# A change to a kernel

A Trainium2 kernel in Tile. Each change is traced through the code before it is run; then its result is given, and at the end why.

## The inputs

From the reference program:

~~~python
D_MODEL = 2048
BATCH = 1
SEQ = 256
DEPTH = 2
CHUNK = 64
Q_BLOCK = 128
HEAD_DIM = 128
EPS = 1e-6
A_HEADS = 6
A_DIM = A_HEADS * HEAD_DIM
B_HEADS = 6
B_Q_LORA = 512
B_KV_LORA = 256
B_NOPE = 128
B_ROPE = 64
B_V = 128
B_DIM = B_HEADS * B_V
ROPE_THETA = 10000.0
C_HEADS = 4
C_QK = 64
C_V = 2 * C_QK
C_DIM = C_HEADS * C_V
REL_BUCKETS = 32
REL_MAX_DIST = 128
D_MIX = A_DIM + B_DIM + C_DIM
IN_SIZES = (A_DIM, A_DIM, A_DIM, A_HEADS, A_DIM,
            B_Q_LORA, B_KV_LORA, B_ROPE, B_DIM,
            2 * C_HEADS * C_QK, 2 * C_HEADS * C_QK, C_DIM, C_DIM)
IN_OFFSETS = tuple(int(v) for v in np.cumsum(IN_SIZES)[:-1])
N_IN = int(sum(IN_SIZES))
DEPTH_2 = 1
HEAD_DIM_2 = 64
D_MIX_2 = D_MODEL
N_HEADS_A = (D_MIX_2 // 2) // HEAD_DIM_2
N_KV_A = N_HEADS_A // 4
WINDOW = 128
N_PREV_A = WINDOW // CHUNK
N_HEADS_B = (D_MIX_2 // 2) // HEAD_DIM_2
N_PREV_B = 8
REL_CLIP = 128
N_REL = 2 * REL_CLIP + 1
DA_Q = N_HEADS_A * HEAD_DIM_2
DA_KV = N_KV_A * HEAD_DIM_2
def setup_inputs(seed=0):
    out = dict(first_inputs(seed))
    for name, value in second_inputs(seed + 1).items():
        if name != "x":
            out[name + "_2"] = value
    return out
def setup_inputs(seed=0):
    import zlib
    import numpy as np
    out = dict(_drawn_inputs(seed))
    spreads = {}
    factors = {'norm_g': 3.295,
     'mla_q_norm_g': 8.0,
     'mla_kv_norm_g': 8.0,
     'lambda_q1': 4.225,
     'lambda_q2': 3.047,
     'lambda_k2': 3.991,
     'diff_subln_g': 7.998,
     'g_mix_2': 7.823,
     'sinks_a_2': 4.769,
     'rel_bias_b_2': 2.917,
     'g_out_a_2': 7.029,
     'g_out_b_2': 8.0,
     'g_ffn_2': 5.356,
     'b_router_group_2': 8.0,
     'b_router_expert_2': 6.731,
     'g_final_2': 8.435,
     'b_ada_final_2': 2.886}
    for name, (base, spread) in spreads.items():
        noise = np.random.default_rng([zlib.crc32(name.encode()), seed]).standard_normal(out[name].shape)
        drawn = base * np.exp(spread * noise) if base else spread * noise
        out[name] = __import__('jax').numpy.asarray(drawn.astype(out[name].dtype))
    for name, factor in factors.items():
        out[name] = (out[name] * factor).astype(out[name].dtype)
    return out
~~~

## The kernel

This version passes the check below. Parts that the changes do not touch are left out, as marked.

~~~python
import math
from contextlib import ExitStack, nullcontext
import numpy as np
import concourse.bass as bass
import concourse.tile as tile
from concourse import mybir
from concourse.bass import ds
F32 = mybir.dt.float32
F32R = mybir.dt.float32r
BF16 = mybir.dt.bfloat16
I32 = mybir.dt.int32
AF = mybir.ActivationFunctionType
OP = mybir.AluOpType
AX = mybir.AxisListType
PSUM = bass.MemoryType.PSUM
DRAM = bass.MemoryType.DRAM
P = 128
D = 2048
KT = 16
S = 256
N_IN = 6726
EPS = 1e-6
# ... lines 23 to 29 stand in the diff
    nf = np.maximum(n, 1).astype(np.float32)
    large = 8 + (np.log(nf / np.float32(8)) / np.float32(math.log(16.0)) * np.float32(8)).astype(np.int32)
    large = np.minimum(large, 15)
    return (rel > 0).astype(np.int32) * 16 + np.where(n < 8, n, large)
def make_consts():
    parts = {}
    parts["ident"] = np.eye(P, dtype=np.float32)
    r = np.arange(P)
    perm = np.zeros((P, P), np.float32)
    perm[r, r ^ 32] = 1.0
    parts["perm"] = perm
    pos = np.arange(S, dtype=np.float32)
    inv = np.power(np.float32(10000.0), -np.arange(32, dtype=np.float32) / np.float32(32)).astype(np.float32)
# ... lines 43 to 54 left out
    parts["iota"] = np.tile(1.0 + np.arange(CAP, dtype=np.float32)[None, :], (P, 1))
# ... lines 56 to 67 left out
    order = ["ident", "perm", "cosT", "sinT", "tri", "causal", "chunk", "t5", "relb0", "relb1", "relb2",
# ... lines 69 to 76 left out
CONST, COLS = make_consts()
def tile_kernel(tc, a, out, dbg=None):
    nc = tc.nc
    es = ExitStack()
    V = nc.vector
    A = nc.scalar
    G = nc.gpsimd
    T = nc.tensor
    cp = es.enter_context(tc.tile_pool(name="cp", bufs=1))
    big = es.enter_context(tc.tile_pool(name="big", bufs=1))
    wk = es.enter_context(tc.tile_pool(name="wk", bufs=2))
    sm = es.enter_context(tc.tile_pool(name="sm", bufs=4))
    pa = es.enter_context(tc.tile_pool(name="pa", bufs=2, space=PSUM))
    pss = es.enter_context(tc.tile_pool(name="pss", bufs=2, space=PSUM))
# ... lines 91 to 93 left out
        if dbg is not None and name in dbg:
            nc.sync.dma_start(dbg[name], ap)
    def rawt(shape, name):
        return big.tile(shape, F32, tag="raw", bufs=8, name=name)
    def pslot(shape, dt, name):
        return big.tile(shape, dt, tag="p", bufs=7, name=name)
    def small(n, name):
        return sm.tile([P, n], F32, tag=f"s{n}", name=name)
    cnt = [0]
    def uid(s):
        cnt[0] += 1
        return f"{s}{cnt[0]}"
# ... lines 106 to 109 left out
    def consts(names, extra=0):
        n = sum(COLS[nm][1] for nm in names)
        t = big.tile([P, n + extra], F32, tag="kk", bufs=1, name=uid("kk"))
        c0 = COLS[names[0]][0]
        nc.sync.dma_start(t[:, 0:n], a["const"][:, c0 : c0 + n])
        r, o = [], 0
        for nm in names:
            w = COLS[nm][1]
            r.append(t[:, o : o + w])
            o += w
        return r + ([t[:, o:]] if extra else [])
    x = big.tile([P, 2, D], F32, name="xres")
# ... lines 122 to 125 left out
    ident = cp.tile([P, P], F32, name="ident")
    nc.scalar.dma_start(ident, a["const"][:, 0:P])
    ones = cp.tile([P, P], F32, name="ones")
    V.memset(ones, 1.0)
    units = cp.tile([P, 32], BF16, name="units")
    u32 = wk.tile([P, 32], F32, tag="m", bufs=3, name="u32")
    V.tensor_reduce(u32, ident.rearrange("p (g c) -> p c g", c=32), axis=AX.X, op=OP.add)
    V.tensor_copy(units, u32)
    mhalf = cp.tile([P, 1], F32, name="mhalf")
    V.memset(mhalf, -0.5)
    pc = {}
    def pcols(group, name, queue):
        rows = wk.tile([P, P], F32, tag="stage", bufs=3, name="rows_" + name)
# ... lines 139 to 146 left out
        t = cp.tile([P, n_all], F32, name=name)
        ps = pt.tile([P, 512], F32, tag="tp", name="ps_" + name)
        T.transpose(ps[:, :n_all], rows[:n_all, :], ident[:n_all, :n_all])
# ... lines 150 to 158 left out
    def lambdas():
        lt = wk.tile([P, 4, 2, 64], F32, tag="stage", bufs=3, name="lam")
        for i, nm in enumerate(("lambda_q1", "lambda_k1", "lambda_q2", "lambda_k2")):
# ... lines 162 to 164 left out
        for i in (1, 2):
            lq, lk = lt[:, 2 * i - 2], lt[:, 2 * i - 1]
            V.tensor_mul(lq, lq, lk)
            ls = cp.tile([P, 2], F32, name=f"ls{i}")
# ... lines 169 to 171 left out
        nlam = cp.tile([P, 2], F32, name="nlam")
# ... lines 173 to 176 left out
    def toeplitz(lhs, rows, oh, name):
        ps = pt.tile([P, 512], F32, tag="tp", name=f"ps_{name}")
        for i, (l_, o_) in enumerate(zip(lhs, oh)):
            T.matmul(ps[:rows, :384], l_, o_, start=i == 0, stop=i == len(lhs) - 1)
        row = wk.tile([P, 384], F32, tag="stage", bufs=3, name=f"row_{name}")
# ... lines 182 to 185 left out
    def bands(t, h0, queue, name):
        bias = pslot([P, 4, 384], F32, name)
        for dst, c0, n in ((bias[:, :, 128:384], 0, 256), (bias[:, :, 0:128], 128, 128)):
            for i in range(4):
                queue.dma_start(dst[:, i], bass.AP(tensor=t.tensor, offset=t[h0 + i, 0, 127 + c0].offset,
                                                   ap=[[368, 8], [383, 16], [1, n]]))
        for c0 in (64, 320):
            G.memset(bias[0:64, :, c0 : c0 + 64], NEG)
        return bias
    def t5_table():
        oh = wk.tile([32, 384], F32, tag="stage", bufs=3, name="oh5")
# ... lines 197 to 201 left out
    def rel_table():
        rbs = wk.tile([16, 257], F32, tag="stage", bufs=3, name="rbs")
# ... lines 204 to 207 left out
        ps = pt.tile([P, 512], F32, tag="tp", name="rbT")
        for b, n in ((0, P), (1, P), (2, 1)):
            T.transpose(ps[:n, 16 * b : 16 * b + 16], rbs[:, P * b : P * b + n], ident[:16, :16])
# ... lines 211 to 217 left out
    def wsplit(view, name, n):
        t = big.tile([P, 2, 2, 512], F32R, tag="hl", bufs=3, name=name)
# ... lines 220 to 226 left out
    def mm(acc, started, w, xk, ops, last):
        for op in ops:
            kind, c, m, b, o = op[:5]
            for j, (u, v) in enumerate(PASS):
                st = b not in started
                started.add(b)
                if kind == "T":
                    T.matmul(acc[:m, b, o : o + 256], w[:, u, c : c + m], xk[v], start=st, stop=last and j == 2,
                             skip_group_check=True)
                else:
                    tb = op[5]
                    T.matmul(acc[:, b, o : o + m], xk[v][:, P * tb : P * tb + P], w[:, u, c : c + m], start=st,
                             stop=last and j == 2, skip_group_check=True)
    def accum(name=None):
        return pa.tile([P, 2, 512], F32, tag="acc", name=name or uid("acc"))
    def proj(w, n0, n, xT, ops, qs=(0, 1, 2, 3), acc=None, started=None, final=True, k0=0, splitter=None, pre=None, mid=None, by_op=False):
        acc = accum() if acc is None else acc
        started = set() if started is None else started
        for q in qs:
            raws = [wload(w, k0 + 4 * q + 2 * hf, 2, n0, n, uid("raw")) for hf in range(2)]
# ... lines 247 to 250 left out
            for hf in range(2):
                hl = (splitter or wsplit)(raws[hf], uid("hl"), n)
                hls.append(hl)
                if end and by_op:
                    continue
                for kk in range(2):
                    mm(acc, started, hl[:, :, kk, :], [xT[q][:, v, 2 * hf + kk, :] for v in range(2)], ops,
# ... lines 258 to 268 left out
    def rstd_of_sum(ss, n):
        t = small(2, uid("var"))
        V.tensor_scalar(t, ss, 1.0 / n, EPS, op0=OP.mult, op1=OP.add)
        r = sm.tile([P, 2], F32, tag="rstd", name=uid("rstd"))
        rpow(r, t)
        return r
    def rstd_of(ssq, n):
        t = small(2, uid("var"))
        V.tensor_reduce(t, ssq, axis=AX.X, op=OP.add)
        V.tensor_scalar(t, t, 1.0 / n, EPS, op0=OP.mult, op1=OP.add)
        r = sm.tile([P, 2], F32, tag="rstd", name=uid("rstd"))
        rpow(r, t)
        return r
    def bcast_T(r):
        ps = pt.tile([P, 512], F32, tag="tp", name=uid("bc"))
        for tb in range(2):
            d = wk.tile([P, P], F32, tag="m", bufs=3, name=uid("diag"))
            V.tensor_scalar_mul(d, ident, r[:, tb : tb + 1])
            T.matmul(ps[:, P * tb : P * tb + P], ones, d, start=tb == 0, stop=tb == 1, skip_group_check=True)
# ... lines 288 to 290 left out
    def xTtile(name):
        return big.tile([P, 2, 4, S], F32R, tag="xm", bufs=7, name=name)
    def square(xs, acc, eng):
        j = wk.tile([P, 512], F32, tag="stage", bufs=3, name=uid("sq"))
        if eng is A:
            A.activation(j, xs, AF.Square, accum_out=acc)
        else:
            V.scalar_tensor_tensor(j, xs, 1.0, xs, op0=OP.mult, op1=OP.mult, accum_out=acc)
    def square_strip(ssq, s):
        for tb in range(2):
            square(x[:, tb, 512 * s : 512 * s + 512], ssq[:, tb, s : s + 1], V if tb else A)
    def transpose_strip(q, gname, g0):
        t = xTtile(uid("xT"))
        for j2 in range(2):
            ps = pt.tile([P, 2, S], F32, tag="tp", name=uid("xt"))
            for j in range(2):
                k = 4 * q + 2 * j2 + j
                for tb in range(2):
                    T.transpose(ps[:, j, P * tb : P * tb + P], x[:, tb, P * k : P * k + P], ident)
# ... lines 310 to 316 left out
    def silu_T(dst, ps, rbc, nb):
        gh = wk.tile([P, 2, S], F32, tag="stage", bufs=3, name=uid("gh"))
        V.scalar_tensor_tensor(gh[:, :nb], ps, 0.5, rbc.unsqueeze(1).to_broadcast([P, nb, S]), op0=OP.mult, op1=OP.mult)
        th = wk.tile([P, 2, S], F32, tag="stage", bufs=3, name=uid("th"))
        A.activation(th[:, :nb], gh[:, :nb], AF.Tanh)
        V.scalar_tensor_tensor(dst, th[:, :nb], 1.0, gh[:, :nb], op0=OP.add, op1=OP.mult)
    def evac_T(dst, ps, rbc, nb, p=P):
        V.tensor_mul(dst, ps, rbc[:p].unsqueeze(1).to_broadcast([p, nb, S]))
    def scores(terms):
        ps = pss.tile([P, 512], F32, tag="s", name=uid("s"))
# ... lines 327 to 332 left out
    def scores_pair(pair):
        pss_ = [pss.tile([P, 512], F32, tag="s", name=uid("s")) for _ in pair]
        for b, c0, n in ((0, 0, 128), (1, 128, 256)):
            for i in range(len(pair[0])):
                for ps, terms in zip(pss_, pair):
                    q_, k_ = terms[i]
                    T.matmul(ps[:, c0 : c0 + n], q_(b), k_[:, 0:n], start=b + i == 0, stop=i == len(terms) - 1,
                             skip_group_check=True)
# ... lines 341 to 344 left out
    def softmax(t, scale, sink=None):
        mn = small(2, uid("mn"))
        for b, c0, c1 in QB:
            V.tensor_reduce(mn[:, b : b + 1], t[:, c0:c1], axis=AX.X, op=OP.min)
        se = small(2, uid("se"))
        for b, c0, c1 in QB:
            A.activation(t[:, c0:c1], t[:, c0:c1], AF.Exp, bias=mn[:, b : b + 1], scale=-1.0,
                         accum_out=se[:, b : b + 1])
# ... lines 353 to 356 left out
        for b, c0, c1 in QB:
            A.activation(t[:, c0:c1], t[:, c0:c1], AF.Copy, scale=r[:, b : b + 1])
    def transpose_P(t):
        ps = pt.tile([P, 512], F32, tag="tp", name=uid("pT"))
        for i in range(3):
            T.transpose(ps[:, P * i : P * i + P], t[:, P * i : P * i + P], ident)
        pT = wk.tile([P, 384], F32, tag="pT", bufs=2, name=uid("pTs"))
# ... lines 364 to 371 left out
        return big.tile([P, 2, 4, S], F32R, tag="xm", bufs=7, name=name)
# ... lines 373 to 401 left out
        A.activation(cth, cc, AF.Tanh, scale=0.5)
        V.scalar_tensor_tensor(cth, cth, 1.0, cc, op0=OP.add, op1=OP.mult)
# ... lines 404 to 408 left out
        rows = wk.tile([32, P], F32, tag="stage", bufs=3, name=uid("mrow"))
        nc.gpsimd.dma_start(rows, modd[v0 : v0 + 2, :].rearrange("v (k p) -> (v k) p", p=P))
        ps = pt.tile([P, 512], F32, tag="tp", name=uid("mcol"))
# ... lines 412 to 418 left out
        rows = wk.tile([12, 512], F32, tag="stage", bufs=3, name=uid("mquad"))
        nc.gpsimd.dma_start(rows[0:8, :], modd[v0 : v0 + 2, :].rearrange("v (m c) -> (v m) c", m=4))
        nc.gpsimd.dma_start(rows[8:12, :], a[gname][0].rearrange("(m c) -> m c", m=4))
        ps = pt.tile([P, 512], F32, tag="tp", name=uid("mqc"))
# ... lines 423 to 428 left out
    def ada_gen():
        for v in (1, 0, 2, 4, 3, 5, 7, 6):
            w, n0 = (a["w_ada_2"][0], D * v) if v < 6 else (a["w_ada_final_2"], D * (v - 6))
            acc = wk.tile([P, D], F32, tag="ada", bufs=1, name=uid("ada"))
            for k in range(KT):
                ck = cact[:, k : k + 1]
                for h in range(2):
                    raw = rawt([P, 1024], uid("raw"))
# ... lines 437 to 445 left out
            for s in range(4):
                T.matmul(ps[32 * s : 32 * s + 32, :], ones[:, 0:32], acc[:, 512 * s : 512 * s + 512], start=True, stop=True,
                         skip_group_check=True)
            row = wk.tile([P, 512], F32, tag="stage", bufs=3, name=uid("arow"))
# ... lines 450 to 468 left out
        while v is None or v not in ada_done:
# ... lines 470 to 473 left out
    def layer(l, xT, ssq):
# ... lines 475 to 480 left out
        def latent(w0, nb, extra, **kw):
# ... lines 482 to 484 left out
            def spl(view, name, n):
                hl = wsplit(view, name, n)
# ... lines 487 to 495 left out
        def latent_rstd(t, nb):
            ps = pt.tile([P, 512], F32, tag="tp", name=uid("lss"))
            for i in range(nb):
                sq = wk.tile([P, S], F32, tag="m", bufs=3, name=uid("lsq"))
# ... lines 500 to 512 left out
        acc = latent(3078, 4, False)
# ... lines 514 to 516 left out
        acc, started = accum(), set()
# ... lines 518 to 542 left out
        def uq():
            qn = pslot([P, 6, S], F32, uid("qn"))
            for u in range(3):
                acc = accum()
                started = set()
                for hf in range(2):
                    hl = big.tile([P, 2, 2, 512], F32R, tag="hl", bufs=3, name=uid("hl"))
                    raw = wload(a["w_uq"][l], 2 * hf, 2, 384 * u, 384, uid("raw"))
                    v4 = raw.rearrange("p k (h c) -> p k h c", h=2)
# ... lines 552 to 565 left out
        def ukv():
            kn = pslot([P, 6, S], F32, uid("kn"))
            vb = pslot([P, 2, 768], F32, uid("vb"))
            for u in range(3):
                raw = wload(a["w_ukv"][l], 0, 2, 512 * u, 512, uid("raw"))
                hl = wsplit(raw, uid("hl"), 512)
# ... lines 572 to 610 left out
        for h in range(6):
# ... lines 612 to 619 left out
            pT = transpose_P(t)
# ... lines 621 to 625 left out
        acc = proj(w_in, 1536, 512, xT, nb_ops(0, 512))
        for tb in range(2):
            A.activation(va[:, tb, 0:512], acc[:, tb, :], AF.Copy, scale=rstd[:, tb : tb + 1])
        acc = proj(w_in, 2048, 262, xT, nb_ops(0, 262))
        bf = cst["bf"][:, 6 * l : 6 * l + 6]
        lf = sm.tile([P, 2, 6], F32, tag="lf", bufs=2, name=uid("lf"))
        for tb in range(2):
# ... lines 633 to 636 left out
        A.activation(fe, fe, AF.Exp, scale=-1.0)
        A.activation(fe, fe, AF.Ln, bias=1.0)
        V.scalar_tensor_tensor(lf, lf, 0.0, fe, op0=OP.min, op1=OP.subtract)
# ... lines 640 to 655 left out
        for h in range(6):
# ... lines 657 to 661 left out
            pT = transpose_P(t)
# ... lines 663 to 680 left out
        acc = proj(w_in, 5702, 512, xT, nb_ops(0, 512))
        for tb in range(2):
# ... lines 683 to 689 left out
        acc = proj(w_in, 6214, 512, xT, nb_ops(0, 512))
        for tb in range(2):
            gh = wk.tile([P, 512], F32, tag="stage", bufs=3, name=uid("gh"))
            A.activation(gh, acc[:, tb, :], AF.Copy, scale=rh[:, tb : tb + 1])
            th = wk.tile([P, 512], F32, tag="stage", bufs=3, name=uid("th"))
# ... lines 695 to 700 left out
        for h in range(4):
            ts_, rs = [], []
            halves = [slice(64 * i, 64 * i + 64) for i in range(2)]
            for ps in scores_pair([[(qsl(cqh[z, h, :]), ckh[z, h, :])] for z in halves]):
# ... lines 705 to 707 left out
                ts_.append(t)
# ... lines 709 to 712 left out
            for b, c0, c1 in QB:
                V.scalar_tensor_tensor(t1[:, c0:c1], t1[:, c0:c1], r1[:, b : b + 1], t2[:, c0:c1], op0=OP.mult, op1=OP.add)
            pT = transpose_P(t1)
            o = pt.tile([P, 512], F32, tag="tp", name=uid("oc"))
            vh = [vc[:, b, P * h : P * h + P] for b in range(2)]
            T.matmul(o[:, 0:P], pT[:, 0:128], vh[0], start=True, stop=True, skip_group_check=True)
            T.matmul(o[:, P:S], pT[:, 128:256], vh[0], start=False, stop=False, skip_group_check=True)
            T.matmul(o[:, P:S], pT[:, 256:384], vh[1], start=False, stop=True, skip_group_check=True)
            ssq = small(2, uid("css"))
            j = wk.tile([P, S], F32, tag="m", bufs=3, name=uid("cj"))
            for tb in range(2):
                A.activation(j[:, P * tb : P * tb + P], o[:, P * tb : P * tb + P], AF.Square, accum_out=ssq[:, tb : tb + 1])
            r = rstd_of(ssq.unsqueeze(2), P)
# ... lines 726 to 730 left out
            for tb in range(2):
                T.transpose(ps[:, P * tb : P * tb + P], m[:, P * tb : P * tb + P], ident)
            split(mT[3][:, 0, h, :], mT[3][:, 1, h, :], ps[:, :S])
            tick(2 * HEAD)
        ssq = sm.tile([P, 2, 4], F32, tag="ssq", name=uid("ssq"))
# ... lines 736 to 741 left out
        def fin(s):
            if l == 1:
                gf = wk.tile([P, 512], F32, tag="stage", bufs=3, name=uid("gf"))
                nc.sync.dma_start(gf, a["final_norm_g"][512 * s : 512 * s + 512].unsqueeze(0).to_broadcast([P, 512]))
            with tc.high_priority():
                for tb in range(2):
                    xs = x[:, tb, 512 * s : 512 * s + 512]
                    V.tensor_add(xs, accs[s][:, tb, :], xs)
                    square(xs, ssq[:, tb, s : s + 1], V if l == 1 and s == 3 and tb else A)
                    if l == 1:
                        V.tensor_mul(xs, xs, gf)
                        square(xs, ssq1[:, tb, s : s + 1], V if tb else A)
            if l == 0:
                nxT.append(transpose_strip(s, "norm_g", 16))
        ssq1 = sm.tile([P, 2, 4], F32, tag="ssq", name=uid("ssq"))
# ... lines 757 to 771 left out
    V.scalar_tensor_tensor(A1, A1, 1.0, cols("g_mix_2", KT), op0=OP.add, op1=OP.mult)
    with tc.high_priority():
        vs = []
        for ss in (ssq, ssq1):
            t = small(2, uid("rr_s"))
            V.tensor_reduce(t, ss, axis=AX.X, op=OP.add)
            vs.append(t)
        V.tensor_scalar(vs[0], vs[0], 1.0 / D, EPS, op0=OP.mult, op1=OP.add)
        t = small(2, "rr_t")
        V.tensor_scalar_mul(t, vs[0], EPS)
        chain = V.scalar_tensor_tensor(t, vs[1], 1.0 / D, t, op0=OP.mult, op1=OP.add)
        rr = sm.tile([P, 2], F32, tag="rstd", name="rr")
        rpow(rr, t)
        rstd = sm.tile([P, 2], F32, tag="rstd", name="rstd")
# ... lines 786 to 788 left out
    for q in range(4):
        t = xTtile(uid("hT"))
        for j2 in range(2):
            ps = pt.tile([P, 2, S], F32, tag="tp", name=uid("ht"))
            for j in range(2):
                k = 4 * q + 2 * j2 + j
                for tb in range(2):
                    T.transpose(ps[:, j, P * tb : P * tb + P], x[:, tb, P * k : P * k + P], ident)
# ... lines 797 to 804 left out
        hT.append(t)
    for tb in range(2):
# ... lines 807 to 809 left out
    def qsplit(view, name, n):
        t = big.tile([P, 2, 2, 512], F32R, tag="hl", bufs=3, name=name)
# ... lines 812 to 816 left out
    absm, iota, down, rest = consts(["absm", "iota", "down32"], KT * 36 + 324)
    wr = rest[:, 0 : KT * 36].rearrange("p (k n) -> p k n", k=KT)
    sink, nsink, br = rest[:, 576:592], rest[:, 592:608], rest[:, 608:644]
    strib, onesb = [rest[:, c : c + 64].bitcast(BF16) for c in (644, 708)]
    stri = wk.tile([P, P], F32, tag="stage", bufs=3, name="stri")
# ... lines 822 to 828 left out
    def put_pair(mts, k, o, gname, sqacc):
# ... lines 830 to 833 left out
        sq = wk.tile([P, S], F32, tag="m", bufs=3, name=uid("osq"))
        A.activation(sq, o[:, :S], AF.Square)
        G.tensor_tensor(sqacc, sqacc, sq, op=OP.add)
    def out_rstd(sqacc):
        ps = pt.tile([P, 512], F32, tag="tp", name=uid("os"))
        for tb in range(2):
            T.matmul(ps[:, tb : tb + 1], sqacc[:, P * tb : P * tb + P], ones[:, 0:1], start=tb == 0, stop=tb == 1,
                     skip_group_check=True)
        return rstd_of_sum(ps[:, 0:2], 1024)
    def pv_pair(pTs, vs):
        o = pt.tile([P, 512], F32, tag="tp", name=uid("op"))
        for i in range(2):
            half = slice(64 * i, 64 * i + 64)
            T.matmul(o[half, :S], vs[i][0], pTs[i][:, 0:256], start=True, stop=False, skip_group_check=True)
            T.matmul(o[half, P:S], vs[i][1], pTs[i][:, 256:384], start=False, stop=True, skip_group_check=True)
# ... lines 849 to 855 left out
    def b_pair(jp, mts, qb, kb, vb, sq, bias):
        pTs = []
        halves = [slice(64 * i, 64 * i + 64) for i in range(2)]
        for i, ps in enumerate(scores_pair([[(qsl(qb[z, jp % 4, :]), kb[z, jp % 4, :])] for z in halves])):
# ... lines 860 to 863 left out
            pTs.append(transpose_P(t))
        c = 64 * (2 * jp % 8)
        vs = [[vb[:, tb, c + 64 * i : c + 64 * i + 64] for tb in range(2)] for i in range(2)]
        put_pair(mts, jp, pv_pair(pTs, vs), "g_out_b_2", sq)
        tick(PAIR)
    def a_pair(jp, mts, qa, ka, va, sq):
        g = jp // 2
        half = slice(64 * (g % 2), 64 * (g % 2) + 64)
        pTs = []
        for i in range(2):
# ... lines 874 to 879 left out
            for b, c0, c1 in QB:
                V.tensor_reduce(mn[:, b : b + 1], t[:, c0:c1], axis=AX.X, op=OP.min)
            V.tensor_scalar(mn, mn, sc, nsink[:, h : h + 1], op0=OP.mult, op1=OP.min)
            se = small(2, uid("se"))
            for b, c0, c1 in QB:
                A.activation(t[:, c0:c1], t[:, c0:c1], AF.Exp, bias=mn[:, b : b + 1], scale=-sc,
                             accum_out=se[:, b : b + 1])
# ... lines 887 to 892 left out
            pTs.append(transpose_P(t))
        vh = [va[:, tb, 64 * g : 64 * g + 64] for tb in range(2)]
        put_pair(mts, jp, pv_pair(pTs, [vh, vh]), "g_out_a_2", sq)
# ... lines 896 to 898 left out
        acc = proj(w_in, n0, 512, hT, tb_ops(4), splitter=splitter)
# ... lines 900 to 904 left out
    for u in range(2):
        mT2b.append(mtile(uid("oT")))
# ... lines 907 to 910 left out
        acc = proj(w_in, 3584 + 512 * u, 512, hT, nb_ops(0, 512))
# ... lines 912 to 918 left out
    for gp in range(2):
        mT2.append(mtile(uid("oT")))
# ... lines 921 to 941 left out
    V.scalar_tensor_tensor(G2, G2, 1.0, gffn, op0=OP.add, op1=OP.mult)
    for c0, c1, nm in ((0, 4, "w_router_group_2"), (4, 36, "w_router_expert_2")):
        src = a[nm][0].rearrange("(m p j) n -> p m j n", p=P, j=4)
        for m_ in range(4):
            nc.sync.dma_start(wr[:, 4 * m_ : 4 * m_ + 4, c0:c1], src[:, m_])
# ... lines 947 to 949 left out
    for k in range(KT):
        T.matmul(psb[:, 0:36], m2[:, k : k + 1].to_broadcast([P, P]), wr[:, k, :], start=k == 0, stop=k == KT - 1)
    V.tensor_add(br, br, psb[:, 0:36])
    ssq2 = sm.tile([P, 2, 4], F32, tag="ssq", name="ssq2")
    psl = pss.tile([P, 512], F32, tag="s", name="psl")
    def add_half(s, acc, r):
        for tb in range(2):
            xs = x[:, tb, 512 * s : 512 * s + 512]
            u = wk.tile([P, 512], F32, tag="stage", bufs=3, name=uid("u"))
            V.scalar_tensor_tensor(u, acc[:, tb, :], r[:, tb : tb + 1], gt1(s), op0=OP.mult, op1=OP.mult)
            V.tensor_add(xs, xs, u)
    for s in range(4):
        add_half(s, proj(a["w_out_2"][0], 512 * s, 512, mT2b, nb_ops(0, 512), qs=(0, 1), k0=8), rb_)
    wtags = ["xm"] * 5 + ["hl", "ada", "hl", "hl"]
    wbufs = {"raw": 8, "hl": 3, "xm": 7, "ada": 1}
    wn = [0]
    def etile(shape, tag=None):
        if tag is None:
            tag = wtags[wn[0] % len(wtags)]
            wn[0] += 1
        return (wk if tag == "ada" else big).tile(shape, F32, tag=tag, bufs=wbufs[tag], name=uid("ew"))
    def eload(src, shape, tag=None):
        t = etile(shape, tag)
        nc.sync.dma_start(t, src)
        return t
# ... lines 975 to 979 left out
    def load_gu(e, chunks):
        r = {}
        for v, k0, nk, pre in chunks:
            w = a[("w_gate_2", "w_up_2")[v]][0, e]
            t = pslot([P, nk, 512], F32, uid("ewp")) if pre else etile([P, nk, 512], "xm" if e == 1 and k0 == 0 else None)
            k = k0
            while k < k0 + nk:
                n = min(4 - k % 4, k0 + nk - k)
                nc.sync.dma_start(t[:, k - k0 : k - k0 + n, :], gu_rows(w, k // 4)[:, k % 4 : k % 4 + n, :])
                k += n
            for k in range(nk):
                r[v, k0 + k] = t[:, k, :]
        return r
    def load_d(e):
        r = {}
        for f in range(4):
            for h in range(2):
                t = eload(a["w_down_2"][0, e, P * f : P * f + P, 1024 * h : 1024 * h + 1024], [P, 1024], "raw")
# ... lines 998 to 1005 stand in the diff
        square_strip(ssq2, s)
        for j2 in range(2):
            ps = pt.tile([P, 2, S], F32, tag="tp", name=uid("x2t"))
            for j in range(2):
                k = 4 * s + 2 * j2 + j
                for tb in range(2):
                    T.transpose(ps[:, j, P * tb : P * tb + P], quads(x[:, tb, :], k), ident)
            for j in range(2):
                k = 4 * s + 2 * j2 + j
                h = wk.tile([P, S], F32, tag="m", bufs=3, name=uid("xg"))
                if j == 0:
                    A.activation(h, ps[:, j, :], AF.Copy, scale=G2[:, k : k + 1])
                else:
                    V.tensor_scalar_mul(h, ps[:, j, :], G2[:, k : k + 1])
                for tb in range(2):
                    T.matmul(psl[:, 64 * tb : 64 * tb + 36], h[:, P * tb : P * tb + P], wr[:, k, :], start=k + tb == 0,
                             stop=k == KT - 1, skip_group_check=True)
    dump("x2", x)
    ada_finish()
    rstd2 = rstd_of(ssq2, D)
    rscr = wk.tile([P, 512], F32, tag="stage", bufs=3, name="rscr")
# ... lines 1027 to 1032 left out
    for tb in range(2):
# ... lines 1034 to 1036 left out
    def first_max(v, shape, name):
# ... lines 1038 to 1044 left out
        V.tensor_reduce(view(m, 1), v, axis=AX.X, op=OP.max)
        eq = view(rtile(outer // 2 * n, name + "e"), n)
        V.tensor_tensor(eq, v, wide(m), op=OP.is_equal)
        dn = down[:, 32 - n : 32].unsqueeze(1)
        if len(shape) == 4:
            dn = dn.unsqueeze(1)
        V.tensor_mul(eq, eq, dn.to_broadcast(shape))
        km = rtile(outer // 2, name + "k")
        V.tensor_reduce(view(km, 1), eq, axis=AX.X, op=OP.max)
        V.tensor_tensor(eq, eq, wide(km), op=OP.is_equal)
# ... lines 1055 to 1065 left out
    V.tensor_tensor(mask4, p1, p2, op=OP.add)
# ... lines 1067 to 1070 left out
    T.matmul(psr[:, 0:64], strib, maskb, start=True, stop=False, skip_group_check=True)
    T.matmul(psr[:, 32:64], onesb, maskb[:, 0:32], start=False, stop=True, skip_group_check=True)
    T.matmul(psr[:, 64:128], onesb, maskb, start=False, stop=True, skip_group_check=True)
# ... lines 1074 to 1077 left out
    V.tensor_reduce(pg, dg, axis=AX.X, op=OP.add)
    tops = rtile(2, "tops")
    for j, m_ in enumerate((m1_, m2_)):
# ... lines 1081 to 1086 left out
    dn = rtile(1, "dn").rearrange("p b o -> p (b o)")
    V.scalar_tensor_tensor(dn, ew, 1.0, pg, op0=OP.add, op1=OP.mult)
    w1 = rtile(1, "w1").rearrange("p b o -> p (b o)")
    V.reciprocal(w1, dn)
    V.tensor_mul(ew, ew, w1)
    comb = rest[:, 836:900].rearrange("p (b n) -> p b n", b=2)
    for p_, w_ in ((p1, w1), (p2, ew)):
        V.tensor_tensor(p_, p_, ogw, op=OP.mult)
        V.tensor_tensor(p_, p_, w_.unsqueeze(2).unsqueeze(3).to_broadcast(G4), op=OP.mult)
    V.tensor_tensor(comb.rearrange("p b (g e) -> p b g e", g=4), p1, p2, op=OP.add)
    dump("comb", comb)
    slot = rest[:, 772:836].rearrange("p (b n) -> p b n", b=2)
    V.scalar_tensor_tensor(slot, psr[:, 0:64].rearrange("p (b e) -> p b e", b=2), 1.0, mask, op0=OP.add, op1=OP.mult)
    cnt_f = cp.tile([P, 1], F32, name="cnt_f")
# ... lines 1101 to 1103 left out
    V.tensor_reduce(cnt_f, both, axis=AX.X, op=OP.max)
# ... lines 1105 to 1107 left out
    def gt2(s):
        return gt2A[:, 512 * s : 512 * s + 512] if s < 3 else gtB[:, 1, :]
    xe_m = [pslot([P, 12, P], F32, uid("xe")) for _ in range(2)]
    xe_t = pslot([P, 3, 4, P], F32, "xet")
    y_m = [pslot([P, 3, 512], F32, uid("y")) for _ in range(2)]
    def xe(i, k):
        return xe_m[i][:, k, :] if k < 12 else xe_t[:, i, k - 12, :]
    def yv(i, s):
        return y_m[i][:, s, :] if s < 3 else gtB[:, 2 * i, :]
    def gather(slots, weights, i, n):
        oh = wk.tile([P, 2, n * CAP], F32, tag="rbc", bufs=3, name=uid("oh"))
        ow = wk.tile([P, 2, n * CAP], F32, tag="m", bufs=3, name=uid("ow"))
        for tb in range(2):
            o3 = oh[:, tb, :].rearrange("p (e c) -> p e c", e=n)
            V.tensor_tensor(o3, slots[:, tb, :].unsqueeze(2).to_broadcast([P, n, CAP]),
                            iota.unsqueeze(1).to_broadcast([P, n, CAP]), op=OP.is_equal)
        m = n * CAP
        ps = pt.tile([P, 512], F32, tag="tp", name=uid("rs"))
        for tb in range(2):
            T.matmul(ps[:, :m], rstd2[:, tb : tb + 1].to_broadcast([P, P]), oh[:, tb, :],
                     start=tb == 0, stop=tb == 1, skip_group_check=True)
        rs = wk.tile([P, m], F32, tag="pT", bufs=2, name=uid("rsb"))
        A.copy(rs, ps[:, :m])
        C = wk.tile([m, S], F32, tag="t", bufs=3, name=uid("C"))
        def weights_T():
            for tb in range(2):
                o3 = oh[:, tb, :].rearrange("p (e c) -> p e c", e=n)
                V.tensor_tensor(ow[:, tb, :].rearrange("p (e c) -> p e c", e=n), o3,
                                weights[:, tb, :].unsqueeze(2).to_broadcast([P, n, CAP]), op=OP.mult)
            ps = pt.tile([P, 512], F32, tag="tp", name=uid("owT"))
            for tb in range(2):
                T.transpose(ps[:m, P * tb : P * tb + P], ow[:, tb, :], ident)
            A.copy(C, ps[:m, 0:256])
        def quarter(k4):
            if k4 == 3:
                weights_T()
            ps = pt.tile([P, 512], F32, tag="tp", name=uid("xg"))
            for j in range(4):
                k = 4 * k4 + j
                for tb in range(2):
                    T.matmul(ps[:, m * j : m * j + m], quads(x[:, tb, :], k), oh[:, tb, :], start=j + tb == 0,
                             stop=tb == 1, skip_group_check=True)
            for j in range(4):
                k = 4 * k4 + j
                dst = xe(i, k)[:, :m]
# ... lines 1153 to 1189 stand in the diff
            T.matmul(ps, C[:n, P * tb : P * tb + P], yv(i, s)[:n, :], start=True, stop=True)
            d = dst(tb)[:, 512 * s : 512 * s + 512]
            if first:
                A.copy(d, ps)
            else:
                V.tensor_add(d, d, ps)
    gu0.update(load_gu(0, GU0[6:]))
    d0 = load_d(0)
    def rows(c, t):
        for s in range(4):
            d = wk.tile([P, 4, P], F32, tag="stage", bufs=3, name=uid("rd"))
            V.tensor_tensor(d, ident.unsqueeze(1).to_broadcast([P, 4, P]),
                            c[:, 4 * s : 4 * s + 4].unsqueeze(2).to_broadcast([P, 4, P]), op=OP.mult)
# ... lines 1203 to 1208 stand in the diff
        rv = nc.values_load(cnt_i[0:1, 0:1], min_val=0, max_val=S)
# ... lines 1210 to 1295 stand in the diff
        for tb in range(2):
            xs = x[:, tb, c]
            V.scalar_tensor_tensor(xs, xs, rstd3[:, tb : tb + 1], hf[:, c], op0=OP.mult, op1=OP.add)
            if s == 0:
                nc.sync.dma_start(ov[:, tb, c], xs)
        if s:
            nc.sync.dma_start(ov[:, :, c], x[:, :, c])
    es.close()
INS = ['x', 'norm_g', 'w_in', 'b_forget', 'mla_q_norm_g', 'w_uq', 'mla_kv_norm_g', 'w_ukv', 'lambda_q1', 'lambda_k1',
       'lambda_q2', 'lambda_k2', 'diff_subln_g', 'rel_bias', 'w_out', 'final_norm_g', 'c_2', 'w_ada_2', 'b_ada_2',
       'g_mix_2', 'w_in_2', 'sinks_a_2', 'rel_bias_b_2', 'g_out_a_2', 'g_out_b_2', 'w_out_2', 'g_ffn_2',
       'w_router_group_2', 'b_router_group_2', 'w_router_expert_2', 'b_router_expert_2', 'w_gate_2', 'w_up_2',
       'w_down_2', 'w_ada_final_2', 'b_ada_final_2', 'g_final_2']
def kernel(**inputs):
# ... lines 1310 to 1319 left out
    out = nc.dram_tensor("out_0_dram", (1, S, D), F32, kind="ExternalOutput").ap()
# ... lines 1321 to 1324 left out
~~~

## The check

Each version is built for the chip and then run in the instruction-level simulator with its race detector on. The run must end, and the outputs must be finite and agree with the reference within bounds. A version can fail by a data race, a semaphore race, a deadlock, NaN or inf, wrong values, a read of memory that it has not written, or a refusal by the build. The simulator fills memory that was never written with NaN and refuses most reads of bytes that still belong to an earlier tile. Tile gives a tile its slot at its first write; tiles of one tag take their slots in the order in which the code first writes them, while other ready work may be reordered; a deadlock over slots is found when the kernel is built. The race detector takes semaphore waits and drains, with what follows from them, as order. Queue order serves between TensorE's matmuls and transposes, except in the row-tile case below; on another engine it does not order a compute instruction's write after an earlier compute instruction's read, whatever the distance. It also counts as data races, when nothing orders them, two engines on one PSUM bank and 32-partition quadrant, reads included; two matmuls from different row tiles of one tiling mode into one bank and quadrant; and two Pool instructions in which different Q7 cores both read or both write the same 16 partitions, the cores being counted from each operand's start partition. A wait on an engine's compute instruction covers its earlier compute instructions. Most reads of SBUF or PSUM bytes last written under another tensor's name are refused, padding included.

## Change 1, to the kernel above

~~~diff
--- before.py
+++ after.py
@@ -23,7 +23,8 @@
 NEG = 1.0e30
 DEPTH = 2
 NE = 32
-CAP = 64
+CAP = 32
+NQ = P // CAP
 CONST_COLS = {}
 def _t5_bucket(rel):
     n = np.abs(rel)
@@ -998,8 +999,8 @@
                 for s in range(2):
                     r[f, 2 * h + s] = t[:, 512 * s : 512 * s + 512]
         return r
-    def load_d_strip(e, c0, n, f):
-        return eload(a["w_down_2"][0, e, P * f : P * f + 2 * P, c0 : c0 + n].rearrange("(f p) n -> p f n", p=P), [P, 2, n], "raw" if c0 < 1792 else None)
+    def load_d_strip(e, c0, n, f, nf):
+        return eload(a["w_down_2"][0, e, P * f : P * (f + nf), c0 : c0 + n].rearrange("(f p) n -> p f n", p=P), [P, nf, n], "raw")
     gu0 = load_gu(0, GU0[:6])
     for s in range(4):
         add_half(s, proj(a["w_out_2"][0], 512 * s, 512, mT2, nb_ops(0, 512), qs=(0, 1), by_op=s == 3), ra)
@@ -1153,37 +1154,41 @@
                 V.scalar_tensor_tensor(dst, ps[:, m * j : m * j + m], G2[:, k : k + 1], rs, op0=OP.mult, op1=OP.mult)
                 A.activation(dst, dst, AF.Identity, bias=m2[:, k : k + 1])
         return C, quarter
-    def expert_gu(i, b, gu, quarter=None):
+    def expert_gu(i, b, gu, quarter=None, nxt=None):
         ps = pss.tile([P, 512], F32, tag="s", name=uid("gu"))
         if quarter:
             quarter(0)
-        for k in range(KT):
+        for k in range(0, KT, 2):
             if quarter and k % 4 == 0 and k < 12:
                 quarter(k // 4 + 1)
             for v in range(2):
-                T.matmul(ps[64 * v : 64 * v + 64, :], xe(i, k)[:, CAP * b : CAP * b + CAP], gu(v, k),
-                         start=k == 0, stop=k == KT - 1, skip_group_check=True)
+                for d in range(2):
+                    c = CAP * (2 * v + d)
+                    T.matmul(ps[c : c + CAP, :], xe(i, k + d)[:, CAP * b : CAP * b + CAP], gu(v, k + d),
+                             start=k == 0, stop=k == KT - 2, skip_group_check=True)
+            if nxt and k % 4 == 2:
+                nxt(k // 4)
         g = wk.tile([P, 512], F32, tag="stage", bufs=3, name=uid("gus"))
         A.copy(g, ps)
         ps = pt.tile([P, 512], F32, tag="tp", name=uid("guT"))
         for f in range(4):
-            T.transpose(ps[:, P * f : P * f + P], g[:, P * f : P * f + P], ident)
-        v4 = ps.rearrange("p (f c) -> p f c", f=4)
+            T.matmul(ps[:, 2 * CAP * f : 2 * CAP * f + 2 * CAP], g[:, P * f : P * f + P], fold, start=f == 0, stop=True,
+                     skip_group_check=True)
+        v4 = ps[:, : 8 * CAP].rearrange("p (f c) -> p f c", f=4)
         th = wk.tile([P, 4, CAP], F32, tag="m", bufs=3, name=uid("eth"))
         A.activation(th, v4[:, :, 0:CAP], AF.Tanh, scale=0.5)
         V.scalar_tensor_tensor(th, th, 1.0, v4[:, :, 0:CAP], op0=OP.add, op1=OP.mult)
         aT = wk.tile([P, 4, CAP], F32, tag="m", bufs=3, name=uid("aT"))
         V.scalar_tensor_tensor(aT, th, 0.5, v4[:, :, CAP : 2 * CAP], op0=OP.mult, op1=OP.mult)
         return aT
-    def down(acc, aT, wd, i, b, fs, ss):
-        for f in fs:
-            for s in ss:
-                T.matmul(acc[64 * (s % 2) : 64 * (s % 2) + 64, s // 2, :], aT[:, f, :], wd(f, s),
-                         start=f == 0, stop=f == 3, skip_group_check=True)
-        if fs[-1] == 3:
-            for s in ss:
-                h = slice(64 * (s % 2), 64 * (s % 2) + 64)
-                V.tensor_mul(yv(i, s)[64 * b : 64 * b + 64, :], acc[h, s // 2, :], gt2(s)[h, :])
+    def down(acc, aT, wd, i, b):
+        for f in range(4):
+            for s in range(4):
+                T.matmul(acc[CAP * s : CAP * s + CAP, 0, :], aT[:, f, :], wd(f, s), start=f == 0, stop=f == 3,
+                         skip_group_check=True)
+        for s in range(4):
+            h = slice(CAP * s, CAP * s + CAP)
+            V.tensor_mul(yv(i, s)[CAP * b : CAP * b + CAP, :], acc[h, 0, :], gt2(s)[h, :])
     def combine(C, i, n, s, dst, first=False):
         for tb in range(2):
             ps = pss.tile([P, 512], F32, tag="s", name=uid("cb"))
@@ -1203,6 +1208,9 @@
             ps = pt.tile([P, 512], F32, tag="tp", name=uid("rw"))
             T.matmul(ps, ones, d.rearrange("p a b -> p (a b)"), start=True, stop=True)
             A.copy(t[:, 512 * s : 512 * s + 512], ps)
+    fold = cp.tile([P, 2 * CAP], F32, name="fold")
+    idq = ident.rearrange("p (v d c) -> p v d c", v=2, d=2)
+    V.tensor_add(fold.rearrange("p (v c) -> p v c", v=2), idq[:, :, 0, :], idq[:, :, 1, :])
     def overflow(y):
         cnt_i = cp.tile([P, 1], I32, name="cnt_i")
         V.tensor_copy(cnt_i, cnt_f)
@@ -1210,86 +1218,91 @@
         with tc.If(rv > CAP):
             sd = dr.tile([2, 2, P, NE], F32, name="slotd")
             for j, t_ in ((0, slot), (1, comb)):
-                nc.sync.dma_start(sd[j].rearrange("b p e -> p b e"), t_)
+                nc.gpsimd.dma_start(sd[j].rearrange("b p e -> p b e"), t_)
             with tc.For_i(0, NE, 1) as e:
                 so = sm.tile([P, 2, 2], F32, tag="so", bufs=2, name="so")
-                nc.sync.dma_start(so, sd[:, :, :, ds(e, 1)].rearrange("j b p o -> p j (b o)"))
+                nc.gpsimd.dma_start(so, sd[:, :, :, ds(e, 1)].rearrange("j b p o -> p j (b o)"))
                 for rnd in range(1, S // CAP):
                     V.tensor_scalar_add(so[:, 0, :], so[:, 0, :], -float(CAP))
                     C, quarter = gather(so[:, 0, :].unsqueeze(2), so[:, 1, :].unsqueeze(2), 0, 1)
                     def gu(v, k):
                         t = wk.tile([P, 512], F32, tag="stage", bufs=3, name=uid("ow"))
                         m = k // 4
-                        nc.sync.dma_start(t, a[("w_gate_2", "w_up_2")[v]][0, ds(e, 1), 512 * m : 512 * m + 512, :]
-                                          .rearrange("o (p j) n -> p j (o n)", j=4)[:, k % 4, :])
+                        nc.gpsimd.dma_start(t, a[("w_gate_2", "w_up_2")[v]][0, ds(e, 1), 512 * m : 512 * m + 512, :]
+                                            .rearrange("o (p j) n -> p j (o n)", j=4)[:, k % 4, :])
                         return t
                     aT = expert_gu(0, 0, gu, quarter)
                     def wd(f, s):
                         t = wk.tile([P, 512], F32, tag="stage", bufs=3, name=uid("ow"))
-                        nc.sync.dma_start(t, a["w_down_2"][0, ds(e, 1), P * f : P * f + P, 512 * s : 512 * s + 512]
+                        nc.gpsimd.dma_start(t, a["w_down_2"][0, ds(e, 1), P * f : P * f + P, 512 * s : 512 * s + 512]
                                           .rearrange("o p n -> p (o n)"))
                         return t
-                    down(accum(), aT, wd, 0, 0, range(4), range(4))
+                    down(accum(), aT, wd, 0, 0)
                     for s in range(4):
                         combine(C, 0, CAP, s, lambda tb: y[tb])
-    LAST = NE // 2 - 1
-    for pr in range(LAST + 1):
-        i = pr % 2
-        C, quarter = gather(slot[:, :, 2 * pr : 2 * pr + 2], comb[:, :, 2 * pr : 2 * pr + 2], i, 2)
-        aTs = []
-        for b in range(2):
-            e = 2 * pr + b
+    def quad(q):
+        return gather(slot[:, :, NQ * q : NQ * q + NQ], comb[:, :, NQ * q : NQ * q + NQ], q % 2, NQ)
+    LAST = NE // NQ - 1
+    C, quarter = quad(0)
+    for q in range(LAST + 1):
+        i = q % 2
+        for b in range(NQ):
+            e = NQ * q + b
             gw = gu0 if e == 0 else gu1 if e == 1 else load_gu(e, GU) if e > 2 else {**gu2, **load_gu(2, GU[2:])}
             if e == 0:
                 gu1 = load_gu(1, GU)
                 gu2 = load_gu(2, GU[:2])
-            aT = expert_gu(i, b, lambda v, k: gw[v, k], None if b else quarter)
-            aTs.append(aT)
+            nxt = None
+            if b == NQ - 1 and q < LAST:
+                C_next, nxt = quad(q + 1)
+            aT = expert_gu(i, b, lambda v, k: gw[v, k], None if e else quarter, nxt)
             if e == NE - 6:
                 mod_cols(6)
                 V.scalar_tensor_tensor(modc[7], modc[7], 1.0, cols("g_final_2", KT), op0=OP.add, op1=OP.mult)
-            if e == NE - 4:
+            if e == NE - 3:
+                for tb in range(2):
+                    V.tensor_add(x[:, tb, :], x[:, tb, :], y[tb])
                 gf, hf = [big.tile([P, D], F32, tag="xm", bufs=7, name=n) for n in ("gf", "hf")]
                 rows(modc[7], gf)
                 rows(modc[6], hf)
-                wtags[:] = ["xm"] * 3 + ["hl", "ada", "hl", "hl"]
-            if e == NE - 2:
-                for tb in range(2):
-                    V.tensor_add(x[:, tb, :], x[:, tb, :], y[tb])
-            if pr < LAST:
+            if e < NE - 1:
                 wd = load_d(e) if e else d0
-                down(accum(), aT, lambda f, s: wd[f, s], i, b, range(4), range(4))
-        if pr == 0:
+                down(accum(), aT, lambda f, s: wd[f, s], i, b)
+        if q == 0:
             y = [big.tile([P, D], F32, tag="xm", bufs=7, name=f"y{tb}") for tb in range(2)]
-        if pr < LAST:
+        if q < LAST:
             for s in range(4):
-                combine(C, i, P, s, lambda tb: y[tb], pr == 0)
-        if pr == 0:
+                combine(C, i, P, s, lambda tb: y[tb], q == 0)
+            C = C_next
+        if q == 2:
             overflow(y)
-    STRIPS = ((0, 512), (512, 512), (1024, 512), (1536, 256), (1792, 256))
-    ssq3 = sm.tile([P, 2, len(STRIPS)], F32, tag="ssq3", bufs=1, name="ssq3")
-    for z, (c0, n) in enumerate(STRIPS):
-        s, o = c0 // 512, c0 % 512
-        wd = [[load_d_strip(NE - 2 + b, c0, n, 2 * j) for b in range(2)] for j in range(2)]
-        ps = pa.tile([P, 2, 512], F32, tag="acc", name=uid("dn"))[:, 0, :n]
+    STRIPS = ((0, 1024), (1024, 512), (1536, 512))
+    ssq3 = sm.tile([P, 2, 4], F32, tag="ssq3", bufs=1, name="ssq3")
+    for c0, n in STRIPS:
+        m = n // 4
+        nf = 1024 // n
+        wd = [load_d_strip(NE - 1, c0, n, f, nf) for f in range(0, 4, nf)]
+        ps = pa.tile([P, 2, 512], F32, tag="acc", name=uid("dn"))[:, 0, :m]
         for f in range(4):
-            for b in range(2):
-                T.matmul(ps[64 * b : 64 * b + 64, :], aTs[b][:, f, :], wd[f // 2][b][:, f % 2, :], start=f == 0, stop=f == 3,
-                         skip_group_check=True)
-        yz = yv(i, s)[:, o : o + n]
-        V.tensor_mul(yz, ps, gt2(s)[:, o : o + n])
-        xs = [x[:, tb, c0 : c0 + n] for tb in range(2)]
-        for tb in range(2):
-            ps = pss.tile([P, 512], F32, tag="s", name=uid("cb"))
-            T.matmul(ps[:, :n], C[:, P * tb : P * tb + P], yz, start=True, stop=True)
-            V.tensor_add(xs[tb], xs[tb], ps[:, :n])
-            j = wk.tile([P, 512], F32, tag="stage", bufs=3, name=uid("sq"))
-            A.activation(j[:, :n], xs[tb], AF.Square, accum_out=ssq3[:, tb, z : z + 1])
-        if z == len(STRIPS) - 1:
-            with tc.high_priority():
-                rstd3 = rstd_of(ssq3, D)
-        for tb in range(2):
-            V.tensor_mul(xs[tb], xs[tb], gf[:, c0 : c0 + n])
+            for v in range(4):
+                T.matmul(ps[CAP * v : CAP * v + CAP, :], aT[:, f, :], wd[f // nf][:, f % nf, m * v : m * v + m], start=f == 0,
+                         stop=f == 3, skip_group_check=True)
+        for v in range(4):
+            s, o = (c0 + m * v) // 512, (c0 + m * v) % 512
+            h = slice(CAP * v, CAP * v + CAP)
+            V.tensor_mul(yv(i, s)[P - CAP : P, o : o + m], ps[h, :], gt2(s)[h, o : o + m])
+        for s in range(c0 // 512, (c0 + n) // 512):
+            xs = [x[:, tb, 512 * s : 512 * s + 512] for tb in range(2)]
+            for tb in range(2):
+                ps = pss.tile([P, 512], F32, tag="s", name=uid("cb"))
+                T.matmul(ps, C[:, P * tb : P * tb + P], yv(i, s), start=True, stop=True)
+                V.tensor_add(xs[tb], xs[tb], ps)
+                square(xs[tb], ssq3[:, tb, s : s + 1], A)
+            if s == 3:
+                with tc.high_priority():
+                    rstd3 = rstd_of(ssq3, D)
+            for tb in range(2):
+                V.tensor_mul(xs[tb], xs[tb], gf[:, 512 * s : 512 * s + 512])
     ov = out[0].rearrange("(b p) d -> p b d", p=P)
     for s in range(4):
         c = slice(512 * s, 512 * s + 512)
~~~

### Trace

1. Hunks in order.
 a. `CAP` 64→32, `NQ = 4`; the `iota` constant narrows to 32 columns.
 b. `load_d_strip` takes `nf` and always uses tag "raw".
 c. `expert_gu`: four 32-row PSUM blocks, `k` by 2, `nxt` hook, a `fold` matmul for the transposes.
 d. `down`: one bank, four quadrants.
 e. `fold` in `cp`.
 f. `overflow`: DMAs on gpsimd, 7 rounds.
 g. Main loop: quads, gather of q+1 during q, x+y at e=29, overflow after q=2.
 h. Tail: only expert 31 in strips.

2. Constants. `NQ = P // CAP` = 4 follows `P`. `iota` is built from `CAP`, and `consts` takes widths from `COLS`, so `iota` has 32 columns, matching `[P, n, CAP]` in `gather`. With n=4, m=128, so `oh` and `ow` are [P,2,128], the old size. `fold` adds 256 B and `iota` gives back 128 B; the total cannot be formed here and the growth is small.

3. `expert_gu` matmuls. c = 32*(2v+d) gives 0, 32, 64, 96. lhsT is `xe(i, k+d)[:, 32b:32b+32]`, K=128, M=32, N=512: one bank, each output in its own quadrant. Trips: k=0 has start for all four blocks, k=6 neither flag, k=14 stop. Does one block's start wipe another's partial sum? The Trainium skill's PSUM page says a first matmul clears bits over the bank times the quadrants it writes; four blocks are four quadrants, so no. All use the full row range, so no row-tile pair arises.

4. Quarters. For e=0: `quarter(0)`, then k=0,4,8 give quarters 1, 2, 3; at k=8 the matmul reads k 8 and 9, written by quarter 2. For `nxt`: k=2,6,10,14 give 0..3, so all 16 blocks of the next xe are written. Block columns reach 32*3+32=128=m, so every read byte of xe is written.

5. `fold`. `idq[:, :, 0, :]` has ident columns 64v+c and index 1 has 64v+32+c. The sum gives fold[64v+32d+c, 32v+c]=1. The new matmul yields out[p, 32v+c] = sum over d of g[64v+32d+c, 128f+p]: even plus odd k. Are f=1..3 with start False adding onto stale data? f=0 has M=128, so it clears the bank in all quadrants; columns 64f.. then have clear bits and are overwritten. `v4` covers 256 columns, all written: gate 0:32, up 32:64. `fold` is written before the first `expert_gu` call. Its add has both inputs starting at partition 0.

6. `down`. acc[32s.., 0, :], start at f=0 per quadrant: independent. VectorE then multiplies a PSUM input at partition 32s by `gt2(s)` at 32s into y rows 32b. Only one input comes from PSUM and one from SBUF, so neither the two-PSUM rule nor the two-SBUF-quadrant hang applies. y rows 0..127 come from b=0..3; for q=7, e=28..30 give 0..95.

7. Gather one quad ahead. At q=0, b=3, `quad(1)` writes into xe index 1 while index 0 is read by expert 3: separate bytes. At q=1 it fills index 0, whose last readers are q=0's matmuls, a dependency Tile tracks. Does `C = C_next` come too soon? It follows `combine(C, i, P, ...)` for q. At q=7 no new quad is made, so C is that of q=7 and i=1 for the tail.

8. Tags. Tag "m" has 3 slots: `ow` is first written in `nxt(3)`, then `th`, `aT`; the earlier `aT` is released by `down`. "rbc": one `oh`, done after `nxt(3)`. "pT": one `rs`. "t": the current C and C_next, of 3.

9. Overflow at q=2 with C_next (q=3) live. Inside the If, seven `C` tiles per trip ask for tag "t". Could one wait on C_next, which is read only after the If? q=2's C has had its combines, so two slots are free; tiles here take free slots rather than a fixed rotation, as y already holds two "xm" slots while weight tiles cycle through the other five. So no wait on C_next. xe index 1, filled for q=3, is untouched: overflow uses index 0. y index 0 was read by q=2's combine, and quad(4) refills xe 0 later, in q=3.

10. Overflow arithmetic. Rounds 1..7 subtract 32 each, covering slots 33..256. Unassigned slots are 0, become negative and match no iota value. n=1 gives m=32; `combine(C, 0, CAP, ...)` reads C[:32] and y[:32], both written. Each weight tile of "stage" feeds one matmul, three slots. `sd` is a pool tile written and read by gpsimd DMAs; queue order would not order these, but Tile puts semaphores between them. No transpose, so a DMA from gpsimd is legal.

11. y, gf, hf. y is first written after e=3; weight tiles before it in "xm" have their readers already issued. At e=29 x gets y: the last y write is q=6's combine, and overflow came earlier. Does a later gather read the altered x? quad(7) and its quarters ran at e=27, so none does. y then frees two "xm" slots for `gf` and `hf`, leaving five as before. `rows(modc[7])` follows the e=26 block.

12. Tail. Strip (0,1024): m=256, nf=1, four tiles [P,1,1024] of 4 KiB; v=0..3 map to (s,o) = (0,0),(0,256),(1,0),(1,256). Strip (1024,512): m=128, nf=2, two [P,2,512] tiles; s=2, o=0,128,256,384. Strip (1536,512) the same at s=3. Eight "raw" tiles, 8 slots, after `load_d(30)`'s are used. `wd[f // nf][:, f % nf, ...]` picks row block f in each case. Each v writes its own quadrant, start at f=0. Rows 96..127 of `yv(1, s)` are filled for all 512 columns before the combine. `yv(1,3)` is gtB[:, 2] and `gt2(3)` gtB[:, 1]: no overlap.

13. `ssq3` has columns s=0..3, all written before `rstd_of` at s==3. `gf` multiplies x after the square; final use of rstd3 and hf is unchanged. `aT` of expert 31 stays live in "m"; `square` uses "stage", so it takes no slot of "m".

14. Weighing. No step ended in a fault. The riskiest new access is the overflow block's use of tag "t" while C_next is live; step 9 closes it, since q=2's `combine` precedes `C = C_next` and leaves two free slots. Left over are the gpsimd DMAs with loop offsets and the SBUF total, which no printed line shows to fail. The forecast is a pass.

Verdict before the run: it passes the check (chance of passing: 77 in 100).

### Result

The version deadlocked.

~~~text
DeadlockException: Deadlock detected!
Tile C2521_15884 (needed by I-15856, BassTileConditionalBlock from kernel.py::1218) is waiting for a slot of tag 't' of pool 'wk' (bufs=3); only 1 of that tag's slots is held (by C2489_15659), but this control-flow block can't start until as many are free as its body uses.
Tile ew3044_17871 (needed by I-17872, InstDMACopy from kernel.py::989) is waiting for a slot of tag 'xm' of pool 'big' (bufs=7); all of that tag's slots are held by ew3021_17771, ew3022_17773, ew3023_17775, ew3028_17785, ew3043_17869, y0_14814, y1_14815.
Tile ew3047_17877 (needed by I-17878, InstDMACopy from kernel.py::989) is waiting for a slot of tag 'hl' of pool 'big' (bufs=3); all of that tag's slots are held by ew3024_17777, ew3026_17781, ew3027_17783.
Tile ew3048_17879 (needed by I-17880, InstDMACopy from kernel.py::989) is waiting for a slot of tag 'ada' of pool 'wk' (bufs=1); all of that tag's slots are held by ew3025_17779.
Tile ew3056_17930 (needed by I-17931, InstDMACopy from kernel.py::974) is waiting for a slot of tag 'raw' of pool 'big' (bufs=8); all of that tag's slots are held by ew3034_17832, ew3035_17834, ew3036_17836, ew3037_17838, ew3038_17840, ew3039_17842, ew3040_17844, ew3041_17846.
If the tiles on a line above must be live at the same time, raise bufs= for their tag or give some of them another tag.
  line 1334, in kernel: with tile.TileContext(nc) as tc:
~~~

## Trying a fix

Step 9 of the trace looked at this place and drew the wrong conclusion. The message says that `C2521_15884`, needed by the conditional block at line 1218 (`with tc.If(rv > CAP):`), waits for tag 't' of pool 'wk' with 3 slots. Only one slot is held, by `C2489_15659`, but the block starts only when as many are free as its body uses. The body's seven `gather` calls write seven `C` tiles, enough to use all 3. The held tile is quad 3's `C`: `C_next, nxt = quad(q + 1)` makes it before `overflow(y)` runs at q=2, and the next `combine` reads it after the block. The change's lookahead sets this off. The four `ew` lines (xm, hl, ada, raw) fit later weight loads queued behind the block. The body therefore needs a tag with no tile live across it. "rbc" serves: `oh` there ends in the gather, and both tiles are 1 KiB per partition. The lookahead stays.

~~~diff
--- before.py
+++ after.py
@@ -1116,5 +1116,5 @@
     def yv(i, s):
         return y_m[i][:, s, :] if s < 3 else gtB[:, 2 * i, :]
-    def gather(slots, weights, i, n):
+    def gather(slots, weights, i, n, ctag="t"):
         oh = wk.tile([P, 2, n * CAP], F32, tag="rbc", bufs=3, name=uid("oh"))
         ow = wk.tile([P, 2, n * CAP], F32, tag="m", bufs=3, name=uid("ow"))
@@ -1130,5 +1130,5 @@
         rs = wk.tile([P, m], F32, tag="pT", bufs=2, name=uid("rsb"))
         A.copy(rs, ps[:, :m])
-        C = wk.tile([m, S], F32, tag="t", bufs=3, name=uid("C"))
+        C = wk.tile([m, S], F32, tag=ctag, bufs=3, name=uid("C"))
         def weights_T():
             for tb in range(2):
@@ -1225,5 +1225,5 @@
                 for rnd in range(1, S // CAP):
                     V.tensor_scalar_add(so[:, 0, :], so[:, 0, :], -float(CAP))
-                    C, quarter = gather(so[:, 0, :].unsqueeze(2), so[:, 1, :].unsqueeze(2), 0, 1)
+                    C, quarter = gather(so[:, 0, :].unsqueeze(2), so[:, 1, :].unsqueeze(2), 0, 1, "rbc")
                     def gu(v, k):
                         t = wk.tile([P, 512], F32, tag="stage", bufs=3, name=uid("ow"))
~~~

The body no longer asks for tag "t", so the lookahead `C` can stay live. In "rbc" each round writes `oh` and then `C`, two live tiles for 3 slots, and quad 3's `oh` is finished before the block. No slot is added and no slot grows. The remaining risks are another tag held across the block, the later xm handover to `gf` and `hf`, and faults in the simulator that the deadlock hid. A pass is likelier than not. Chance of passing: 80 in 100.

The patched version passed the check.

The pass confirms that no tile live across the block now stands in its way; the patched version was not run on a chip. The patch cures the fault for the check and keeps the lookahead; the body's `oh` and `C` now share three slots. "both tiles are 1 KiB per partition" is false inside the body: with n=1, `oh` is [P, 2, 32], 256 B. The 1 KiB `oh` is that of the quads.

## Why change 1 failed

The rule comes from the message: a control-flow block starts only when as many slots of a tag are free as its body uses. A tile of that tag that is first written before the block, not used in its body and last read after it therefore counts against the body. In the kernel before the change, `if pr == 0: overflow(y)` stood after that pair's `combine` calls, and the next pair's `gather` came later, so no `C` was still needed at the block.

On a chip. The build stops while the instructions are being ordered, so no program exists and nothing reaches a chip.

The trace in hindsight. Step 9 asked the right question and closed it with "two slots are free; tiles here take free slots rather than a fixed rotation". That treats the block's tiles as taken one at a time, while an `If` in Tile is scheduled as a discrete unit. Seven `C` allocations against `bufs=3`, beside a tile read only after `overflow(y)`, would have raised the doubt beforehand.

Step 9 also did not follow that tile's readers. The `combine` results of q=3 are added into `y`, which the block updates as well, so those additions must follow the block. Their matmuls write `ps` tiles of tag "s", which the body uses earlier in the code, so the slot could not be freed first. Step 14 repeats the false closing.

To carry over. When a change prefetches a tile across a conditional block, list the tags the block's body allocates and check that no tile of those tags is live across the block with readers that must follow it; by the message, the block needs as many free slots as its body uses before it starts.
